# A change to a kernel

A Trainium2 kernel in Tile. Each change is traced through the code before it is run; then its result is given, and at the end why.

## The inputs

From the reference program:

~~~python
D_MODEL = 1024
BATCH = 1
SEQ = 1024
DEPTH = 2
DEC_BATCH = 8
DEC_SEQ = 8
PAST_LEN = 1024
PAGE_SIZE = 128
CONV_DIM = D_MODEL // 2
CONV_WIDTH = 31
SB_HEADS = 8
SB_HEAD_DIM = 64
SB_DIM = SB_HEADS * SB_HEAD_DIM
SB_BIAS_INIT = -6.0
Q_BLOCK = 128
SC_DIM = D_MODEL // 2
SC_WIDTH = 3
POOL_DIM = D_MODEL // 2
POOL_WINDOWS = (2, 4, 8, 16)
POOL_GROUP = POOL_DIM // len(POOL_WINDOWS)
POOL_MAX = max(POOL_WINDOWS)
FFN_DIM = ((-(-8 * D_MODEL // 3) + 255) // 256) * 256
N_EVEN = (DEPTH + 1) // 2
N_ODD = DEPTH // 2
EPS = 1e-6
kernel_name = "hybrid_conformer_stickbreak_shortconv_pool_decode_step"
~~~

The reference program's inputs, by name, type and shape:

~~~text
x_prompt: float32 [1, 1024, 1024]
x_sample: float32 [8, 8, 1024]
cache_k: float32 [1, 80, 128, 8, 64]
cache_v: float32 [1, 80, 128, 8, 64]
state_conformer: float32 [1, 8, 30, 512]
state_shortconv: float32 [1, 8, 2, 512]
state_pool: float32 [1, 8, 15, 512]
page_table: int32 [8, 8]
norm_mix_g: float32 [2, 1024]
norm_ffn_g: float32 [2, 1024]
norm_final_g: float32 [1024]
w_in_even: float32 [1, 1024, 2560]
conv_a_w: float32 [1, 31, 512]
conv_a_b: float32 [1, 512]
ln_a_g: float32 [1, 512]
ln_a_b: float32 [1, 512]
sb_bias: float32 [1, 8]
w_out_even: float32 [1, 1024, 1024]
w_in_odd: float32 [1, 1024, 2048]
conv_c_w: float32 [1, 3, 512]
pool_w: float32 [1, 4, 128, 128]
pool_scale: float32 [1, 512]
w_out_odd: float32 [1, 1024, 1024]
w_ffn_in: float32 [2, 1024, 5632]
w_ffn_out: float32 [2, 2816, 1024]
~~~

## The kernel

This version passes the check below. Parts that the changes do not touch are left out, as marked.

~~~python
from contextlib import ExitStack
import concourse.bass as bass
import concourse.tile as tile
from concourse import mybir
from concourse._compat import with_exitstack
from concourse.masks import make_identity
F = mybir.dt.float32
FR = mybir.dt.float32r
I32 = mybir.dt.int32
AF = mybir.ActivationFunctionType
OP = mybir.AluOpType
PSUM = bass.MemoryType.PSUM
DRAM = bass.MemoryType.DRAM
D = 1024
SEQ = 1024
NS = 64
T = SEQ + NS
KC = D // 128
# ... lines 19 to 26 left out
class Grp:
    def __init__(self, c0, c1, *runs):
        self.c0, self.c1, self.n, self.runs = c0, c1, c1 - c0, runs
        self.blocks = [(a + i * w, a + i * w + w) for _, k, w, a in runs for i in range(k)]
        self.t0, self.t1 = c0 // 128, -(-c1 // 128)
        self.cs = slice(c0, c1)
HALF = 512
GA = Grp(0, HALF, (0, 1, 512, 0))
GB = Grp(HALF, T, (0, 2, 288, 0))
GT = Grp(0, T, (0, 1, 512, 0), (1, 2, 288, 512))
# ... lines 37 to 40 left out
def trunk_kernel(ctx, tc, x_prompt, x_sample, cache_k, cache_v, state_conformer, state_shortconv, state_pool,
# ... lines 42 to 46 left out
    consts = ctx.enter_context(tc.tile_pool(name="consts", bufs=1))
    wpool = ctx.enter_context(tc.tile_pool(name="wpool", bufs=3))
# ... lines 49 to 53 left out
    x1 = [x1p.tile([128, 2, GB.n], FR, name=f"x1_{c}") for c in range(KC)]
# ... lines 55 to 66 left out
    ss = consts.tile([128, 1152], F, name="ss")
    pool.memset(ss, 0.0)
    rr = consts.tile([128, T], F, name="rr")
    rstd = consts.tile([128, 9], F, name="rstd")
    nw = consts.tile([128, 2, 9], F, name="nw")
    hb = hpool.tile([128, KC, T], F, name="hb")
    park = dram.tile([128, KC, T], F, name="park")
# ... lines 74 to 76 left out
    def add_load(src, kt):
        loads.append((src, kt))
        return len(loads) - 1
    def in_load(w, c0):
        return add_load(w.rearrange("(k p) n -> p k n", p=128)[:, :, c0:c0 + 128], 8)
    def add_in(w, c0):
        seq.append((in_load(w, c0), None, 0))
    def add_out(w, g, o):
        seq.append((add_load(w.rearrange("(k p) n -> p k n", p=128)[:, 2 * g:2 * g + 2, o * 512:o * 512 + 512], 2),
                    None, 0))
    def add_ffn(l, plain, both=True):
        for g in range(NF // 2):
            for f in (2 * g, 2 * g + 1):
# ... lines 90 to 92 left out
                else:
                    a = in_load(w_ffn_in[l], f * 128), in_load(w_ffn_in[l], FFN + f * 128)
                    seq.extend(a + (r,) for r in range(4))
# ... lines 96 to 103 left out
    EVEN = [(j, c) for c in range(4) for j in (0, 1, 2, 3)] + [(4, c) for c in range(4)]
# ... lines 105 to 111 left out
    ODD = [(j, c) for c in range(4) for j in (3, 1, 2, 0)]
# ... lines 113 to 119 left out
    stage, hls = {}, {}
    nxt = [0, 0]
    def w_load(upto):
        while nxt[0] < min(upto, len(loads)) and nxt[0] - 4 not in stage:
            i = nxt[0]
            src, kt = loads[i]
            stage[i] = wpool.tile([128, 1024], F, name="stage", bufs=4)
            sp.dma_start(stage[i].rearrange("p (k n) -> p k n", k=kt), src)
# ... lines 128 to 132 left out
    def w_split(upto):
        while nxt[1] < min(upto, len(seq)):
# ... lines 135 to 139 left out
            if b is None:
                st = stage.pop(a)
                act.activation(hl[:, 0], st, AF.Copy)
                for c in (lo, hi):
                    pool.tensor_tensor(hl[:, 1, c], st[:, c], f32(hl[:, 0, c]), op=OP.subtract)
                hls[i] = hl.rearrange("p s (k n) -> p s k n", k=loads[a][1])
            else:
# ... lines 147 to 149 left out
                sa, sb = sums["a"], sums["b"]
                def cut(hl=hl, src=None):
                    for c, x in zip((lo, hi), src):
                        act.activation(hl[:, 0, c], x, AF.Copy)
                        pool.tensor_tensor(hl[:, 1, c], x, f32(hl[:, 0, c]), op=OP.subtract)
                if r == 0:
                    todo = [lambda: dve.tensor_tensor(sb, su[:, lo], su[:, hi], op=OP.add),
                            lambda: dve.tensor_tensor(sa[:, hi], sg[:, lo], su[:, lo], op=OP.subtract),
                            lambda cut=cut: (dve.tensor_tensor(sa[:, lo], sb, sg[:, lo], op=OP.subtract),
                                     cut(src=(sa[:, lo], sa[:, hi])))]
                    if thin[0]:
                        parts_.extend(todo)
# ... lines 162 to 164 left out
                else:
                    while parts_:
                        parts_.pop(0)()
                    if r == 2:
                        sums["c"] = sums["p"].tile([128, 512], F, name="sum_c")
                        dve.tensor_tensor(sums["c"], sg[:, hi], sa[:, lo], op=OP.subtract)
                    cut(src=(sb, sg[:, lo]) if r == 1 else (su[:, hi], sg[:, hi]) if r == 2 else (sums["c"],))
# ... lines 172 to 175 left out
    wj = [0]
    def w_next(live=0):
        j = wj[0]
        wj[0] += 1
# ... lines 180 to 182 left out
    def mm3(g, acc, wh, wl, x, first, last):
        for s, (w, xi) in enumerate(((wh, 0), (wh, 1), (wl, 0))):
            for b, (c0, c1) in enumerate(g.blocks):
                xs, o = (x, 0) if not isinstance(x, tuple) else (x[0], 0) if c0 < x[2] else (x[1], x[2])
                pe.matmul(acc[:, b, :c1 - c0], w, xs[:, xi, c0 - o:c1 - o],
                          start=first and s == 0, stop=last and s == 2)
    def split(dst, src, g=None):
        if g is None:
            act.activation(dst[:, 0], src, AF.Copy)
            dve.tensor_tensor(dst[:, 1], src, f32(dst[:, 0]), op=OP.subtract)
        else:
            act.activation(dst[:, 0], src, AF.Copy, scale=g)
            dve.scalar_tensor_tensor(dst[:, 1], src, g, f32(dst[:, 0]), op0=OP.mult, op1=OP.subtract)
    def add_squares(g, src, first):
        if first:
            act.activation(ss[:, g.cs], src, AF.Square)
            return
        t = tmp()
        act.activation(t[:, :g.n], src, AF.Square)
        pool.tensor_tensor(ss[:, g.cs], ss[:, g.cs], t[:, :g.n], op=OP.add)
    def norm_cols(ps, count, t0, t1):
        m = ps()
        c = slice(t0, t1)
        for t in range(t0, t1):
            pe.matmul(m[:, t:t + 1], ss[:, t * 128:t * 128 + 128], ones[:, 0:1], start=True, stop=True)
        r = rstd[:, c]
        act.activation(r, m[:, c], AF.Sqrt, bias=eps, scale=1.0 / count)
        dve.tensor_scalar(nw[:, 0, c], m[:, c], 1.0 / count, EPS, op0=OP.mult, op1=OP.add)
# ... lines 211 to 213 left out
        dve.tensor_scalar(nw[:, 1, c], nw[:, 1, c], -0.5, 1.5, op0=OP.mult, op1=OP.add)
        dve.tensor_tensor(r, r, nw[:, 1, c], op=OP.mult)
    def norm_a(g, ps, count, dg=None):
        norm_cols(ps, count, g.t0, g.t1)
        k = g.t1 - g.t0
        dg = tmp() if dg is None else dg
# ... lines 220 to 223 left out
    def spread(g, ps, src, scale):
        for c0 in range(0, g.n, 512):
            c1 = min(c0 + 512, g.n)
            m = ps()
            pe.matmul(m[:, :c1 - c0], ones, src[:, c0:c1], start=True, stop=True)
            act.activation(rr[:, g.c0 + c0:g.c0 + c1], m[:, :c1 - c0], AF.Copy, scale=scale)
    def norm_b(g, ps, dg):
        spread(g, ps, dg, 1.0)
    def scaled(g, dst, acc):
        for a, d, r in parts(g, acc, dst, rr[:, g.cs]):
            dve.tensor_tensor(d, a, r, op=OP.mult)
    def added(g, dst, acc):
        for a, d in parts(g, acc, dst):
            dve.tensor_tensor(d, a, d, op=OP.add)
    post = []
    late = []
    def flush():
        todo = post + late
        post.clear()
        late.clear()
        for f in todo:
            f()
    K0 = list(range(KC))
    def block(g, a, h, x, ks=K0, mid=None, slot=None):
        for i, k in enumerate(ks):
            if i == 4 and mid:
                mid()
# ... lines 251 to 264 stand in the diff
    def bg():
        while flow:
            try:
                next(flow[0])
                return
            except StopIteration:
                flow.pop(0)
    def drain():
        while flow:
            for piece in flow[0]:
                assert piece is not None
            flow.pop(0)
    def run_in(g, accs, x, evacs, hooks, ks=K0, tail=(lambda: None,) * 2):
        a0, a1 = pair(g, accs, x, K0, hooks)
        evacs[0](a0)
        evacs[1](a1)
        for i, e in enumerate(evacs[2:]):
            h = w_next()
            a = accs()
            end = i == len(evacs) - 3
            block(g, a, h, x, ks if end else K0, flush)
            if end:
                tail[0]()
            e(a)
            if end:
                tail[1]()
        flush()
# ... lines 292 to 295 left out
    def prep(g, x, n, gain, squares=False):
        o, i = x[n][:, :, :g.n], hb[:, n, g.cs]
        act.activation(o[:, 0], i, AF.Copy, scale=gain)
        if squares:
            add_squares(g, i, n == 0)
        lowq.append(lambda: dve.scalar_tensor_tensor(o[:, 1], i, gain, f32(o[:, 0]), op0=OP.mult, op1=OP.subtract))
    def mix_operand(g, x, ks):
        for c in ks:
            split(x[c][:, :, :g.n], hb[:, c, g.cs])
            sp.dma_start(hb[:, c, g.cs], park[:, c, g.cs])
    def run_out(g, accs, x, gcol, ks=K0, slot=lambda: None, then=None):
        then = then or (g, x)
# ... lines 308 to 314 stand in the diff
            slot()
            h = w_next()
            a = accs()
            block(g, a, h, x, ks, slot=slot)
# ... lines 319 to 328 stand in the diff
    def norm_hooks(g, ps, count=D, at=(4, 6)):
        box = {}
        def fa():
            box["d"] = norm_a(g, ps, count)
        return {at[0]: [fa], at[1]: [lambda: norm_b(g, ps, box["d"])]}
    def out_block(g, a, h, i, hh, first=True, last=True):
        for k in range(2):
            mm3(g, a, h[:, 0, k, i * 128:i * 128 + 128], h[:, 1, k, i * 128:i * 128 + 128], hh[:, k],
                first and k == 0, last and k == 1)
    def out_both(g, accs, hh, fin, slot, ready=lambda: None):
        a, h = {}, {}
        for n0 in (0, 4):
            for n, part in ((0, 0), (1, 0), (2, 0), (0, 1), (1, 1), (3, 0), (2, 1), (3, 1)):
                if (n, part) == (0, part):
                    h[part] = w_next(part)
                    if part and n0 == 0:
                        ready()
                if part == 0:
                    a[n] = accs()
                out_block(g, a[n], h[part], n, hh[part], part == 0, part == 1)
                if part:
                    fin(n0 + n, a[n])
                if (n0, part) == (0, 0) and n < 2:
                    flush()
                    if n == 0:
                        continue
                slot()
    def run_ffn(g, accs, ps, hidp, x, last, sig=False, slot=lambda: None, forms=None, plain=NF,
# ... lines 357 to 381 left out
        def ev_u(f, a):
            if done:
# ... lines 384 to 386 left out
                late.append(lambda: split(dst, t[:, :n]))
# ... lines 388 to 391 left out
        def gated(f, t, u):
            dst = to_hid(f)
            def fin():
                (dve if both and f == NF - 1 else pool).tensor_tensor(t[:, :n], t[:, :n], u[:, :n], op=OP.mult)
                late.append(lambda: split(dst, t[:, :n]))
            post.append(fin)
        def one(f, which):
            h = w_next()
            a = accs()
            block(g, a, h, x, K0[4:] + K0[:4] if done else K0, slot=slot)
            flush()
            ev_g(a) if which == 0 else ev_u(f, a)
            slot()
        def strassen(f):
            w2 = n // 2
            def prod(acc, h, i, b):
                for k in range(4):
                    xk = forms[b](k)
                    for s, (wi, xi) in enumerate(((0, 0), (0, 1), (1, 0))):
                        pe.matmul(acc[:, :w2], h[:, wi, i, k], xk[:, xi], start=k == 0 and s == 0,
                                  stop=k == 3 and s == 2)
            def add(out, acc, x):
                dve.tensor_tensor(out, acc[:, :w2], x, op=OP.add)
            a, b = slice(0, w2), slice(w2, n)
            X, h = accs(), w_next()
            prod(X[:, 0], h, 0, "t2")
            prod(X[:, 1], h, 1, "t3")
            flush()
            slot()
            Y, h = accs(), w_next()
# ... lines 422 to 425 left out
            Z, h = accs(), w_next()
            prod(Z[:, 0], h, 0, "t4")
            add(U[:, a], X[:, 0], G_[:, a])
            add(U[:, b], X[:, 1], U[:, a])
            add(P[:, b], Y[:, 0], U[:, b])
            add(G_[:, b], Y[:, 0], U[:, a])
            prod(Z[:, 1], h, 1, "b21")
            W, h = accs(), w_next()
            prod(W[:, 0], h, 0, "b22")
            add(P[:, a], Z[:, 0], U[:, b])
            add(G_[:, a], Z[:, 1], G_[:, a])
            add(G_[:, b], W[:, 0], G_[:, b])
            act.activation(G_[:, :n], G_[:, :n], AF.Silu)
            gated(f, P, G_)
            slot()
        for q in range(G + 1):
            if q < G:
                for f in (2 * q, 2 * q + 1):
                    if f >= plain:
# ... lines 445 to 447 left out
                        continue
                    if f == 0 and not done:
                        run_in(g, accs, x, [ev_g, lambda a: ev_u(0, a)], norm_hooks(g, ps))
                        slot()
                        continue
# ... lines 453 to 458 left out
            if q == G:
                flush()
                flush()
                last(hid.pop(q - 1))
            elif q:
                hh = hid.pop(q - 1)
                for o in range(2):
# ... lines 466 to 468 left out
                    for i in range(4):
                        a = accs()
# ... lines 471 to 474 left out
                        if o == 0 and i == 1:
                            flush()
                        slot()
    pt = consts.tile([1, 64], I32, name="pt")
    def page_to(t, src, j):
        r = sp.value_load(pt[0:1, j:j + 1], min_val=0, max_val=cache_k.shape[1] - 1)
        sp.dma_start(t, src[0, bass.ds(r, 1)].rearrange("o t h d -> (o t) (h d)"))
# ... lines 482 to 484 left out
    early = consts.tile([128, 8], F, name="early")
# ... lines 486 to 489 left out
    def attention_constants():
# ... lines 491 to 501 left out
        dve.tensor_tensor(early, ij, ip, op=OP.is_lt)
# ... lines 503 to 506 left out
    x1a = [x1ap.tile([128, 2, GA.n], FR, name=f"x1a_{c}") for c in range(KC)]
    pstack = ExitStack()
    mp = pstack.enter_context(tc.tile_pool(name="mp", bufs=2, space=PSUM))
    accstack = ExitStack()
    accbox = {}
    def acc_pool(g, bufs):
        accstack.close()
        accbox["p"] = accstack.enter_context(tc.tile_pool(name=f"acc{g.c0}_{g.n}", bufs=bufs, space=PSUM))
        accbox["g"] = g
    def accs():
        return accbox["p"].tile([128, len(accbox["g"].blocks), 512], F, name="acc")
    def ms():
        return mp.tile([128, 512], F, name="m")
# ... lines 520 to 524 left out
    aall = hb[:, 0:4]
    ststack = ExitStack()
    st = ststack.enter_context(tc.tile_pool(name="start", bufs=1, side="right"))
    pr1 = st.tile([128, 128], F, name="pr1")
    pr2 = st.tile([128, 128], F, name="pr2")
# ... lines 530 to 532 left out
    def load_x(hf, t):
        c = slice(hf * 512, hf * 512 + 512)
        xt[hf, t] = st.tile([128, D // 2], F, name="xt", bufs=10)
# ... lines 536 to 543 left out
    for src, c0, n in ((norm_ffn_g.rearrange("l (c p) -> (l c) p", p=128), FFNG, 16),
# ... lines 545 to 550 left out
        sp.dma_start(pr2[c0 - 124:c0 - 124 + n], src)
    sp.dma_start(pr1[:124], conv_a_w[0].rearrange("j (c p) -> (j c) p", p=128))
    m = ms()
    pe.transpose(m[:, 0:16], pr2[:16], ident[:16, :16])
    dve.tensor_copy(par[:, MIXG:MIXG + 16], m[:, 0:16])
    def rest():
        m = ms()
        pe.transpose(m[:, 0:124], pr1[:124], ident[:124, :124])
        pe.transpose(m[:, 124:192], pr2[:68], ident[:68, :68])
        dve.tensor_copy(par[:, 0:MIXG], m[:, 0:MIXG])
        dve.tensor_copy(par[:, FFNG:192], m[:, FFNG:192])
    def feed(g, x, c):
        hf, cc = divmod(c, 4)
        for t0 in range(g.t0, g.t1, 4):
            m = ms()
# ... lines 566 to 576 left out
        low(0 if c == KC - 1 else 1)
# ... lines 578 to 581 left out
    hooks = {c - 3: [lambda c=c: feed(GA, x1a, c)] for c in range(3, KC)}
    hooks[5] = [rest]
    a0, a1 = pair(GA, accs, x1a, K0, hooks)
    raw = [tmp(), tmp()]
    for a, o in parts(GA, a0, raw[0]):
        act.activation(o, a, AF.Copy)
    for a, o in parts(GA, a1, raw[1]):
# ... lines 589 to 596 left out
    held = {}
    rowp = {}
    def rescaled(g, t, a):
        if a is None:
            dve.tensor_tensor(t[:, :g.n], t[:, :g.n], rr[:, g.cs], op=OP.mult)
        else:
            scaled(g, t[:, :g.n], a)
    def ev_av(g, c):
        def f(a, t=None):
            held["v"] = tmp() if t is None else t
            rescaled(g, held["v"], a)
        return f
    def ev_ag(g, c):
        def f(a, s=None):
            t, s = held.pop("v"), tmp() if s is None else s
            rescaled(g, s, a)
            act.activation(s[:, :g.n], s[:, :g.n], AF.Sigmoid)
            o = aall[:, c]
            pool.tensor_tensor(o[:, g.cs], t[:, :g.n], s[:, :g.n], op=OP.mult)
            def g2():
                if g is GA:
                    act.activation(halo[:, c], o[:, HALF - (CW - 1):HALF], AF.Copy)
                else:
                    crow = rowp["crow"]
                    m = ms()
# ... lines 622 to 628 left out
                glu_done.add((g.c0, c))
            post.append(g2)
        return f
    def rows_out(g, src, dst_p, dst_s, hp):
        kt = tmp().rearrange("p (t c) -> p t c", t=5)
        m = ms()
        for t in range(4):
            pe.transpose(m[:, t * 128:t * 128 + 128], src[:, t * 128:t * 128 + 128], ident)
        act.activation(kt[:, 0:4], m.rearrange("p (t c) -> p t c", t=4), AF.Copy)
        if g is GB:
            m = ms()
            pe.transpose(m[:64, 0:128], src[:, 512:576], ident)
# ... lines 641 to 643 left out
        if g is GB:
# ... lines 645 to 647 left out
    def ev_k(g, hp):
        def f(a):
            scaled(g, kall[:, hp, g.cs], a)
            post.append(lambda: rows_out(g, kall[:, hp, g.cs], k_p, k_s, hp))
        return f
    def ev_v(g, hp):
        def f(a):
            t = tmp()
            scaled(g, t[:, :g.n], a)
            post.append(lambda: rows_out(g, t, v_p, v_s, hp))
        return f
    OFF = 5
    def conv_a(ep, cp):
        g, last = GA, []
        for c in range(4):
            while (g.c0, c) not in glu_done:
                yield None
            a = aall[:, c, g.cs]
# ... lines 666 to 670 left out
            def otap(j):
                t = a2 if j == 0 else ep.tile([128, HALF], F, name="tapb", bufs=2)
                act.activation(t, ext[:, j:j + HALF], AF.Copy, scale=pc(CONVW + j * 4 + c))
                if j:
                    pool.tensor_tensor(a2, a2, t, op=OP.add)
            yield 1
            for j in range(OFF, CW):
                w, i = pc(CONVW + j * 4 + c), ext[:, j:j + HALF]
                if j == OFF:
                    dve.tensor_scalar(acc, i, w, pc(CONVB + c), op0=OP.mult, op1=OP.add)
                else:
                    dve.scalar_tensor_tensor(acc, i, w, acc, op0=OP.mult, op1=OP.add)
# ... lines 683 to 688 left out
            last.append(lambda a=a, acc=acc, a2=a2: dve.tensor_tensor(a, acc, a2, op=OP.add))
# ... lines 690 to 692 left out
    def conv_b(ep, cp):
# ... lines 694 to 700 left out
        for c in range(4):
            assert (GB.c0, c) in glu_done
            a, s = aall[:, c, HALF:SEQ], tok(aall[:, c, SEQ:T])
# ... lines 704 to 710 left out
            def tap(o, i, j):
                w = pc(CONVW + j * 4 + c)
                if j == 0:
                    dve.tensor_scalar(o, i, w, pc(CONVB + c), op0=OP.mult, op1=OP.add)
                else:
                    dve.scalar_tensor_tensor(o, i, w, o, op0=OP.mult, op1=OP.add)
            taps = par[:, CONVW + c:CONVW + 4 * CW:4][:, None, :].to_broadcast([128, 8, CW])
            def steps(q0):
# ... lines 719 to 721 left out
                dve.tensor_reduce(new[:, q0:q0 + 2], p, axis=mybir.AxisListType.X, op=OP.add)
# ... lines 723 to 725 left out
            for j in range(CW):
                tap(acc, ext[:, j:j + HALF], j)
                if j % 2 == 0:
                    continue
                if j // 2 == LATE - 1:
                    if c < 3:
                        load_state(c + 1)
                    m = ms()
                    for i in range(2):
                        pe.transpose(m[:, i * 120:i * 120 + 120], stc[c][:120, i], ident[:120, :120])
                    act.activation(es[:, :, 0:CW - 1], m[:, 0:240].rearrange("p (b r) -> p b r", b=8), AF.Copy)
                if j // 2 >= LATE and todo:
                    steps(todo.pop(0))
                yield 1
            act.activation(a, acc, AF.Copy)
            act.activation(s, new.rearrange("p q b -> p b q"), AF.Identity, bias=pc(CONVB + c))
            yield 1
# ... lines 743 to 759 stand in the diff
            yield 1
        dg = norm_a(g, ms, 512)
        yield 1
        yield 1
        spread(g, ms, dg, 1.0)
# ... lines 765 to 778 stand in the diff
        i0, i1 = g.t0, g.t0 + 4
        NKEY = 128 * i1
        units = [(h, i) for h in range(8) for i in range(i1 - 1, i0 - 1, -1)]
        with ExitStack() as es_:
            pa = es_.enter_context(tc.tile_pool(name=f"pa{g.c0}", bufs=1))
            zp = es_.enter_context(tc.tile_pool(name=f"zp{g.c0}", bufs=1, space=PSUM, side="right"))
            op_ = es_.enter_context(tc.tile_pool(name=f"op{g.c0}", bufs=1, space=PSUM, side="right"))
            qz = [pa.tile([128, HALF], FR, name=f"qz{i}") for i in range(2)]
            for i in range(2):
                pool.memset(f32(qz[i][64 - 64 * i:128 - 64 * i]), 0.0)
            kt_, qa, vrow, small = {}, {}, {}, []
            def operands(h):
# ... lines 791 to 794 left out
                ks, qs = kall[r, hp, 0:NKEY], qall[r, hp, g.c0:g.c0 + HALF]
                small.append(lambda: act.activation(k[r], ks, AF.Copy))
                small.append(lambda: act.activation(q[r], qs, AF.Copy))
                for c in range(0, NKEY, 512):
                    small.append(lambda c=c: dve.tensor_tensor(k[o, c:c + 512], ks[:, c:c + 512],
                                                               f32(k[r, c:c + 512]), op=OP.subtract))
                small.append(lambda: act.activation(q[o], qs, AF.Copy))
                small.append(lambda: dve.tensor_tensor(qz[hh][r], qs, f32(q[r]), op=OP.subtract))
# ... lines 803 to 806 left out
            def s1(u):
# ... lines 808 to 812 left out
                z = zp.tile([128, 1 if g is GA else 2, 512], F, name="z2")
                for b in range(nb):
                    for s, q in enumerate((qa[h], qz[h % 2])):
# ... lines 816 to 818 left out
                be = bt[u] = pa.tile([128, NKEY], F, name="be", bufs=2)
# ... lines 820 to 833 left out
            def s3(u):
# ... lines 835 to 837 left out
                for j0 in range(0, i + 1, 4):
                    n = min(4, i + 1 - j0)
                    m = ms().rearrange("p (j n) -> p j n", j=4)
# ... lines 841 to 857 left out
            for u in range(len(units) + 3):
# ... lines 859 to 864 left out
                if g is GB:
# ... lines 866 to 877 left out
    def sample():
        units = [(bp, kb, b2) for bp in range(4) for kb in range(3) for b2 in range(2)]
        kpages = [(2 * bp + b2) * 8 + 3 * kb + i for bp, kb, b2 in units for i in range((3, 3, 2)[kb])]
        NK = 1032
        NB = (384, 384, 264)
        with ExitStack() as es_:
            sa = es_.enter_context(tc.tile_pool(name="sa", bufs=1))
# ... lines 885 to 888 left out
            def load_k(upto):
                while len(kst) < min(upto, 64):
                    j = kpages[len(kst)]
                    kst[j] = sa.tile([128, 512], F, name="kst", bufs=KP)
                    page_to(kst[j], cache_k, j)
            qb = sa.tile([128, 2, 576], FR, name="qb")
            pool.memset(f32(qb), 0.0)
            vnew = sa.tile([128, 512], F, name="vnew")
            pool.memset(vnew[64:128], 0.0)
            sp.dma_start(vnew[0:64], v_s.rearrange("a b q h d -> (a b q) (h d)"))
            def fill_q(bp):
                t = qb.rearrange("p b (h x) -> p b h x", h=4)
                for hh in range(2):
# ... lines 902 to 905 left out
                    dve.tensor_tensor(o[1], i, f32(o[0]), op=OP.subtract)
            vst, nv = {}, [0]
            def load_v(upto):
                while nv[0] < min(upto, 32):
                    i = nv[0]
                    nv[0] += 1
                    vst[i] = sa.tile([128, 2, 512], F, name="vst", bufs=2)
                    for k in range(2):
                        page_to(vst[i][:, k], cache_v, 2 * i + k)
            z, zs, bet, qf, kth = {}, {}, {}, {}, {}
            def trans(u, pr, i):
# ... lines 917 to 919 left out
                if i == 0:
                    load_k(kpages.index(j) + n)
                    kth[u, pr] = sa.tile([128, 2, 2, 384], FR, name="kth", bufs=2)
                t = kth[u, pr]
                if True:
                    m = ms()
# ... lines 926 to 930 left out
                    dve.tensor_tensor(t[:, 1, i, :n * 128], m[:, :n * 128], f32(h), op=OP.subtract)
                if i and pr:
                    load_k(kpages.index(j) + n + KP)
                if i and kb == 2:
# ... lines 935 to 937 left out
                    dve.tensor_tensor(t[:, 1, :, 256:264], new, f32(t[:, 0, :, 256:264]), op=OP.subtract)
# ... lines 939 to 949 left out
            def score_b(u):
# ... lines 951 to 953 left out
                if b2 == 0:
                    zs[bp] = sa.tile([128, 384], F, name="zs")
                r = slice(64 * b2, 64 * b2 + 64)
                act.activation(zs[bp][r, :n], zu[64:128, :n], AF.Copy)
                dve.tensor_tensor(zs[bp][r, :n], zu[0:64, :n], zs[bp][r, :n], op=OP.add)
                if b2 == 1:
                    if kb == 0:
                        bet[bp] = sa.tile([128, NK], F, name="bet")
                        qf[bp] = sa.tile([128, NK], F, name="qf")
                    o = 384 * kb
                    act.activation(bet[bp][:, o:o + n], zs[bp][:, :n], AF.Sigmoid, scale=0.125, bias=brow[:, 0:1])
                    act.activation(qf[bp][:, o:o + n], zs[bp][:, :n], AF.Sigmoid, scale=-0.125, bias=brow[:, 1:2])
            wx, wts, osum = {}, {}, {}
            def weights(bp):
                b, q = bet[bp], qf[bp]
                new = q[:, 1024:NK][:, ::-1]
                dve.tensor_tensor(b[:, 1024:], b[:, 1024:], early, op=OP.mult)
                dve.tensor_tensor_scan(new, new, late8[:, ::-1], 1.0, op0=OP.mult, op1=OP.max)
                for c, i in ((slice(512, 1024), q[:, 1024:1025]), (slice(0, 512), q[:, 512:513])):
                    past = q[:, c][:, ::-1]
                    dve.tensor_tensor_scan(past, past, ones[:, 0:1].to_broadcast([128, 512]), i, op0=OP.mult,
                                           op1=OP.mult)
                    yield
            def weights_b(bp):
                b, q = bet[bp], qf.pop(bp)
                dve.tensor_tensor(b[:, 0:NK - 1], b[:, 0:NK - 1], q[:, 1:NK], op=OP.mult)
                wx[bp] = sa.tile([128, 128], F, name="wx")
                dve.memset(wx[bp], 0.0)
                for b2 in range(2):
# ... lines 983 to 996 stand in the diff
                bp, b2, k = vpages[i]
                if k == 0:
                    osum[bp] = op_.tile([64, 512], F, name="o")
                o = osum[bp]
                load_v(i // 2 + 1)
                pe.matmul(o, wts[bp][:, k, 64 * b2:64 * b2 + 64], vst[i // 2][:, k % 2], start=k == 0, stop=False)
                if k % 2:
                    vst.pop(i // 2)
                    load_v(i // 2 + 3)
                if k < 7:
                    return
                pe.matmul(o, wts[bp][:, 8, 64 * b2:64 * b2 + 64], vnew, start=False, stop=True)
                ob = tmp()[:64, 0:512]
                act.activation(ob, o, AF.Copy)
                def fin():
                    m = ms()
                    b = 2 * bp + b2
                    for hp in range(4):
                        pe.matmul(m[:, hp * 16:hp * 16 + 16], ob[:, hp * 128:hp * 128 + 128],
                                  sel[:64, hp * 16:hp * 16 + 16], start=True, stop=True)
                    mv = m[:, 0:64].rearrange("p (h r) -> p h r", h=4)
                    for hh in range(2):
                        act.activation(qall[hh * 64:hh * 64 + 64, :, SEQ + 8 * b:SEQ + 8 * b + 8],
                                       mv[hh * 64:hh * 64 + 64, :, hh * 8:hh * 8 + 8], AF.Copy)
                fins.append(fin)
            load_k(KP)
            steps = [(u, pr) for u in range(len(units)) for pr in range(2)]
            chain = {}
            pvq = []
# ... lines 1026 to 1033 left out
            while s < len(steps) or chain or pvq or fins:
                todo = fins[:] + chain.pop(s, [])
# ... lines 1036 to 1044 left out
                if pvq:
                    pvq.pop(0)()
                if s < len(steps):
                    yield 2
                if s < len(steps):
                    u, pr = steps[s]
                    bp, kb, b2 = units[u]
                    score(u, pr)
                    if pr:
                        score_b(u)
                    if (kb, b2, pr) == (2, 1, 1):
                        if bp < 3:
# ... lines 1057 to 1066 stand in the diff
                yield 2
    def in_proj(g, x, first, slot):
        evs = [(ev_av, ev_ag, ev_q, ev_k, ev_v)[j](g, c) for j, c in EVEN]
        for i in range(first, len(evs)):
            h = w_next()
            a = accs()
            if i == first and first:
                box = {}
                block(g, a, h, x, mid=lambda: box.setdefault("d", norm_a(g, ms, D)))
                held_back = a
                continue
            elif i == first + 1 and first:
                block(g, a, h, x)
                norm_b(g, ms, box["d"])
                evs[first](held_back)
                evs[i](a)
# ... lines 1083 to 1093 stand in the diff
            yield None
        with tc.tile_pool(name="conv", bufs=1) as ep, \
                tc.tile_pool(name="cacc", bufs=1, space=PSUM, side="right") as cp:
            yield from conv_a(ep, cp)
        yield from conv_norm(GA)
        while "B" not in phase:
            yield None
        yield from attention(GA)
    flow.append(flow_ab())
    turn = [0]
    def slot_a():
        t, turn[0] = turn[0] - 6, turn[0] + 1
        if 0 <= t < 2 * KC and t % 2 == 0:
            feed(GB, x1, t // 2)
        if t == 2 * KC + 3:
            phase["d"] = norm_a(GB, ms, D)
        if t == 2 * KC + 6:
            norm_b(GB, ms, phase.pop("d"))
# ... lines 1112 to 1130 left out
    def flow_c():
        yield from attention(GB)
        kstack.close()
        with tc.tile_pool(name="convb", bufs=1) as ep, \
                tc.tile_pool(name="caccb", bufs=1, space=PSUM, side="right") as cp:
            conv, attn = conv_b(ep, cp), sample()
            some, wait = True, False
            while some:
                some = False
                piece = next(attn, 0)
                if piece != 1:
                    wait = not wait
                    if wait or not piece:
                        some = next(conv, 0) != 0
                some = some or piece != 0
                yield 1
        yield from conv_norm(GB)
    flow.append(flow_c())
    mix_operand(GA, x1, K0)
    run_out(GA, accs, x1, FFNG, slot=bg)
    def last_a(hh):
        drain()
        for o in range(2):
            h = w_next()
            for i in range(4):
                n = o * 4 + i
                a = accs()
# ... lines 1158 to 1161 left out
    run_ffn(GA, accs, ms, hidp, x1, last_a, sig=True, slot=bg, both=False)
    hstack.close()
    acc_pool(GB, 3)
    run_out(GB, accs, x1, FFNG)
    tstack, r1stack = ExitStack(), ExitStack()
    sq = list(range(KC))
# ... lines 1168 to 1172 left out
    def to_mixer(hh):
        assert not sq and not jobs
        def ready():
# ... lines 1176 to 1178 left out
            x1 = [(x1[c], r1p.tile([128, 2, GB.n], FR, name=f"x1t_{c}"), HALF) for c in range(KC)]
            tmpbox[:] = [tstack.enter_context(tc.tile_pool(name="tmps", bufs=3, side="right")), 1152]
        def fin(n, a):
            added(GB, hb[:, n, GB.cs], a)
            sp.dma_start(park[:, n, GB.cs], hb[:, n, GB.cs])
            prep(GB, [x[1] for x in x1], n, pc(MIXG + 8 + n))
            add_squares(GB, hb[:, n, GB.cs], n == 0)
            low(2)
        out_both(GB, accs, hh, fin, slot_f, ready)
        low()
        assert not ahead
    def make_forms(g, fp, gcol):
        w2 = g.n // 2
        n1, n2 = slice(g.c0, g.c0 + w2), slice(g.c0 + w2, g.c1)
# ... lines 1193 to 1196 left out
        def normed(out, c, cs):
            dve.scalar_tensor_tensor(out, hb[:, c, cs], pc(gcol + c), rr[:, cs], op0=OP.mult, op1=OP.mult)
        def job(k):
# ... lines 1200 to 1203 left out
            def j2():
# ... lines 1205 to 1207 left out
                dve.tensor_tensor(t[:, l], b12, b11, op=OP.subtract)
                dve.tensor_tensor(u[:, l], b22, b12, op=OP.subtract)
                dve.tensor_tensor(t[:, r], b22, t[:, l], op=OP.subtract)
                dve.tensor_tensor(u[:, r], b21, t[:, r], op=OP.subtract)
                for o, x in zip(tt[k], (t, u)):
                    act.activation(o[:, 0], x[:, :g.n], AF.Copy)
                    pool.tensor_tensor(o[:, 1], x[:, :g.n], f32(o[:, 0]), op=OP.subtract)
# ... lines 1215 to 1226 left out
        for i, (a, b) in enumerate((("t1", "t2"), ("t3", "t4"))):
# ... lines 1228 to 1230 left out
    with tc.tile_pool(name="hid0b", bufs=2) as hidp:
        fstack = ExitStack()
        fp = sums["p"] = fstack.enter_context(tc.tile_pool(name="forms", bufs=1))
        forms, jobs = make_forms(GB, fp, FFNG)
        ahead = []
        def early():
            fstack.close()
            for n in range(KC):
                def f(n=n, x=x1[n]):
                    o, i, gain = x[:, :, :HALF], hb[:, n, GA.cs], pc(MIXG + 8 + n)
                    act.activation(o[:, 0], i, AF.Copy, scale=gain)
                    lowq.append(lambda: dve.scalar_tensor_tensor(o[:, 1], i, gain, f32(o[:, 0]), op0=OP.mult,
                                                                 op1=OP.subtract))
                    low(2)
                ahead.append(f)
        def slot_f():
            if ahead:
                return ahead.pop(0)()
            if not jobs or wj[0] < jstart:
# ... lines 1250 to 1253 left out
        jstart = wj[0] + 3
        run_ffn(GB, accs, ms, hidp, x1, to_mixer, slot=slot_f, forms=forms, plain=PLAIN, free=early)
    acc_pool(GT, 2)
    UX = 15 + SEQ
    with tc.tile_pool(name="mx", bufs=1) as mx:
# ... lines 1259 to 1282 left out
        def ev_xv(c):
            def f(a):
# ... lines 1285 to 1287 left out
                def f2():
# ... lines 1289 to 1294 left out
                    m = ms()
                    pe.transpose(m[:, 0:16], st2[:16, 0, c * 128:c * 128 + 128], ident[:16, :16])
                    act.activation(es[:, :, 0:2], m[:, 0:16].rearrange("p (b r) -> p b r", b=8), AF.Copy)
                    m = ms()
# ... lines 1299 to 1305 left out
                    for j in range(3):
                        w = pc(SCWT + j * 4 + c)
                        for o, i in ((y[:, 0:SEQ], ext[:, j:j + SEQ]), (tok(y[:, SEQ:T]), es[:, :, j:j + 8])):
                            if j == 0:
                                dve.tensor_scalar(o, i, w, None, op0=OP.mult)
                            else:
                                dve.scalar_tensor_tensor(o, i, w, o, op0=OP.mult, op1=OP.add)
                post.append(f2)
# ... lines 1314 to 1367 left out
        evs = [(ev_gb, ev_gc, ev_xv, ev_u)[j](c) for j, c in ODD]
        KS = [4, 5, 6, 7, 0, 1, 2, 3]
        xa, xb = [x[0] for x in x1], [x[1] for x in x1]
        hooks = norm_hooks(GT, ms)
        hooks[6].append(lambda: split(pwp, pws))
        run_in(GT, accs, x1, evs, hooks, ks=KS,
               tail=(lambda: mix_operand(GA, xa, KS[:1]), lambda: mix_operand(GA, xa, KS[1:7])))
# ... lines 1375 to 1384 left out
    sums["p"] = fstack.enter_context(tc.tile_pool(name="sums1", bufs=1))
# ... lines 1386 to 1388 left out
    def normed(out, c, cs, view=lambda ap: ap):
# ... lines 1390 to 1428 left out
    a0, a1 = pair(GA, accs, xa, KS, {})
# ... lines 1430 to 1439 left out
        block(GA, a, h, xa, KS, slot=slot_b)
        out_fin(GA, n, a)
    assert not todo_b
    with tc.tile_pool(name="fab", bufs=1) as ep:
# ... lines 1444 to 1455 left out
    fp = fstack.enter_context(tc.tile_pool(name="forms1", bufs=1))
# ... lines 1457 to 1474 left out
    def free_a():
        def piece(o, i):
# ... lines 1477 to 1499 left out
        jobs.extend(lambda k=k: job(k) for k in range(4))
        seam.extend(jobs.pop(0) for _ in range(2))
# ... lines 1502 to 1510 left out
    def channel1(g, last, side, free, plain, x):
# ... lines 1512 to 1514 left out
        def slot():
# ... lines 1516 to 1530 left out
        run_ffn(g, accs, ms, hidp1, x, end, slot=slot, forms=dict(form_views(g.n // 2), ready=ready), plain=plain,
                free=free, hw=GB.n, both=g is GA)
# ... lines 1533 to 1538 left out
    def rows_a():
        gh = []
        for i in range(2):
            gh.append(fp.tile([128, 2 * GB.n], F, name=f"xs{2 + i}")[:, 0:512])
# ... lines 1543 to 1561 left out
    YB = ((0, 256), (256, 576))
    def to_y(hh):
# ... lines 1564 to 1570 left out
        def item(q):
            blk, n = divmod(q, 8)
            c0, c1 = YB[blk]
# ... lines 1574 to 1580 left out
            c0, c1 = c0 + HALF, c1 + HALF
# ... lines 1582 to 1642 left out
def kernel(**inputs):
# ... lines 1644 to 1650 left out
    for name in _INS:
        a = _np.ascontiguousarray(inputs[name])
        arrays[f"in_{name}_dram"] = a
        args.append(nc.dram_tensor(f"in_{name}_dram", a.shape, _mybir.dt.from_np(a.dtype), kind="ExternalInput").ap())
    for i, (shape, dtype) in enumerate(_OUTS):
        dt = _mybir.dt.from_np(_np.dtype(dtype))
        args.append(nc.dram_tensor(f"out_{i}_dram", shape, dt, kind="ExternalOutput").ap())
# ... lines 1658 to 1661 left out
~~~

## The check

Each version is built for the chip and then run in the instruction-level simulator with its race detector on. The run must end, and the outputs must be finite and agree with the reference within bounds. A version can fail by a data race, a semaphore race, a deadlock, NaN or inf, wrong values, a read of memory that it has not written, or a refusal by the build. The simulator fills memory that was never written with NaN and refuses most reads of bytes that still belong to an earlier tile. Tile gives a tile its slot at its first write; tiles of one tag take their slots in the order in which the code first writes them, while other ready work may be reordered; a deadlock over slots is found when the kernel is built.

## Change 1, to the kernel above

~~~diff
--- before.py
+++ after.py
@@ -251,14 +251,20 @@
             if slot and i in (2, 4, 6):
                 slot()
             mm3(g, a, h[:, 0, k], h[:, 1, k], x[k], k == ks[0], k == ks[-1])
-    def pair(g, accs, x, ks, hooks, slot=None):
+    def pair(g, accs, x, ks, hooks, slot=None, skew=0, early=None):
         st = ((accs(), w_next()), (accs(), w_next(1)))
-        for i, k in enumerate(ks):
-            for a, h in st:
-                mm3(g, a, h[:, 0, k], h[:, 1, k], x[k], k == ks[0], k == ks[-1])
+        for i in range(KC + skew):
+            for (a, h), j in zip(st, (i, i - skew)):
+                if 0 <= j < KC:
+                    k = ks[j]
+                    mm3(g, a, h[:, 0, k], h[:, 1, k], x[k], j == 0, j == KC - 1)
+            if early and i == KC - 1:
+                early(st[0][0])
+            if i < skew:
+                continue
             for f in hooks.get(k, []):
                 f()
-            if slot and i < KC - 1:
+            if slot and j < KC - 1:
                 slot()
         return st[0][0], st[1][0]
     flow = []
@@ -308,7 +314,7 @@
         def fin(n, a):
             added(g, hb[:, n, g.cs], a)
             add_squares(g, hb[:, n, g.cs], n == 0)
-        a0, a1 = pair(g, accs, x, ks, {}, slot)
+        a0, a1 = pair(g, accs, x, ks, {ks[0]: [flush]}, slot)
         fin(0, a0)
         fin(1, a1)
         for n in range(2, 6):
@@ -319,10 +325,11 @@
             fin(n, a)
         slot()
         a0, a1 = pair(g, accs, x, K0, {k: [lambda k=k: prep(*then, k, pc(gcol + k)), lambda: low(0)]
-                                       for k in range(6)}, slot)
+                                       for k in range(6)}, slot, skew=2, early=lambda a: fin(6, a))
         w_split(wj[0] + 3)
         for n, a in ((6, a0), (7, a1)):
-            fin(n, a)
+            if n == 7:
+                fin(n, a)
             prep(*then, n, pc(gcol + n))
             low(1)
         low()
@@ -743,17 +750,18 @@
     def conv_norm(g):
         n, cs = g.n, g.cs
         for i in range(3):
-            pool.tensor_tensor(ss[:, cs], ss[:, cs] if i else aall[:, 0, cs], aall[:, i + 1, cs], op=OP.add)
+            dve.tensor_tensor(ss[:, cs], ss[:, cs] if i else aall[:, 0, cs], aall[:, i + 1, cs], op=OP.add)
         for _ in range(4):
             yield 1
         spread(g, ms, ss[:, cs], 1.0 / 512)
         yield 1
         for c in range(5):
             if c < 4:
-                pool.tensor_tensor(aall[:, c, cs], aall[:, c, cs], rr[:, cs], op=OP.subtract)
+                dve.tensor_tensor(aall[:, c, cs], aall[:, c, cs], rr[:, cs], op=OP.subtract)
             if c:
                 add_squares(g, aall[:, c - 1, cs], c == 1)
-            yield 1
+            if g is GB or c % 2 or c == 4:
+                yield 1
             if g is GB:
                 yield 1
         for _ in range(3):
@@ -765,14 +773,15 @@
         yield 1
         for c in range(5):
             if c < 4:
-                pool.tensor_tensor(aall[:, c, cs], aall[:, c, cs], rr[:, cs], op=OP.mult)
+                dve.tensor_tensor(aall[:, c, cs], aall[:, c, cs], rr[:, cs], op=OP.mult)
             if c:
                 y = aall[:, c - 1, cs]
                 t = tmp()
                 act.activation(t[:, :n], y, AF.Sigmoid, scale=pc(LNG + c - 1), bias=pc(LNB + c - 1))
                 act.activation(y, y, AF.Identity, scale=pc(LNG + c - 1), bias=pc(LNB + c - 1))
-                pool.tensor_tensor(y, y, t[:, :n], op=OP.mult)
-            yield 1
+                dve.tensor_tensor(y, y, t[:, :n], op=OP.mult)
+            if g is GB or c % 2 or c == 4:
+                yield 1
             if g is GB:
                 yield 1
     def attention(g):
@@ -983,14 +992,20 @@
                     c = 8 * (2 * bp + b2)
                     act.activation(wx[bp][64 * b2:64 * b2 + 64, c:c + 8], b[64 * b2:64 * b2 + 64, 1024:], AF.Copy)
             def weights_t(bp):
-                b = bet.pop(bp)
-                t = wts[bp] = sa.tile([128, 9, 128], F, name="wts")
-                for c0, n in ((0, 4), (4, 4), (8, 1)):
-                    m = ms()
+                def part(c0, n):
+                    if c0 == 0:
+                        wts[bp] = sa.tile([128, 9, 128], F, name="wts")
+                    t, m = wts[bp], ms()
                     for c in range(n):
-                        src = b[:, (c0 + c) * 128:(c0 + c) * 128 + 128] if c0 < 8 else wx.pop(bp)
+                        src = bet[bp][:, (c0 + c) * 128:(c0 + c) * 128 + 128] if c0 < 8 else wx.pop(bp)
                         pe.transpose(m[:, c * 128:c * 128 + 128], src, ident)
                     act.activation(t[:, c0:c0 + n], m[:, :n * 128].rearrange("p (c r) -> p c r", r=128), AF.Copy)
+                def rest():
+                    part(4, 4)
+                    part(8, 1)
+                    bet.pop(bp)
+                part(0, 4)
+                return [rest]
             fins = []
             vpages = [(bp, b2, k) for bp in range(4) for b2 in range(2) for k in range(8)]
             def pv(i):
@@ -1057,10 +1072,11 @@
                             fill_q(bp + 1)
                         w = weights(bp)
                         for d, f in ((1, lambda w=w: next(w)), (2, lambda w=w: next(w)),
-                                     (3, lambda bp=bp: weights_b(bp)), (5, lambda bp=bp: weights_t(bp))):
+                                     (3, lambda bp=bp: weights_b(bp))):
                             chain.setdefault(s + d, []).append(f)
-                        chain.setdefault(s + 6, []).append(
-                            lambda bp=bp: pvq.extend(lambda i=i: pv(i) for i in range(16 * bp, 16 * bp + 16)))
+                        chain.setdefault(s + (4 if bp < 3 else 5), []).append(
+                            lambda bp=bp: pvq.extend(weights_t(bp) + [lambda i=i: pv(i)
+                                                                      for i in range(16 * bp, 16 * bp + 16)]))
                 if pvq:
                     pvq.pop(0)()
                 s += 1
@@ -1083,11 +1099,13 @@
                 for j in range(2):
                     evs[j](None, raw[j])
             else:
-                block(g, a, h, x, slot=slot)
+                rest = g is GA and i == len(evs) - 1
+                block(g, a, h, x, slot=None if rest else slot)
                 flush()
                 evs[i](a)
+                if rest:
+                    continue
             slot()
-        flush()
     phase = {}
     def flow_ab():
         while "start" not in phase:
~~~

### Trace

1. The diff, in order.
 - `pair`: new `skew` and `early`; touches the two `acc` tiles, the weights `h`, `x[k]`, hooks and slots.
 - `run_out`, first pair: hook `{ks[0]: [flush]}`. Last pair: `skew=2`, `early=lambda a: fin(6, a)`; the later `fin` runs only for n == 7.
 - `conv_norm`: pool to dve on `aall`, `ss`, `rr`; fewer yields for GA.
 - `weights_t`: split into `part(0,4)` and `rest`; tags `wts`, `bet`, `wx`, `m`.
 - `sample` schedule: `weights_t` moves from s+5 to s+4 (s+5 for bp 3) and joins the `pvq` extension.
 - `in_proj`: GA's last block has no slots, and the closing `flush()` is gone.

2. `pair` with skew 0. `zip(st, (i, i))` gives both accumulators j = i, with k = ks[i]. The start flag is j == 0 and the stop flag j == 7, the same as k == ks[0] and k == ks[-1]. The test `i < skew` is never true, hooks use that k, and slots run for j < 7. The initial pair with `feed` hooks at c-3 therefore still writes `x1a[c]` at least two trips before its use.

3. `pair` with skew 2, trips 0 to 9.
 - Trips 0 and 1: only a0, j = 0 and 1; j for a1 is negative; then `continue`.
 - Trip 2: a0 takes x[2], a1 takes x[0]; k ends as 0, so hook 0 runs.
 - Trip 7: a0 takes x[7] with stop, a1 takes x[5]; `early` runs `fin(6, a0)`; then hook 5.
 - Trips 8 and 9: a0 skipped, a1 takes x[6] and x[7] with stop; no hooks, since the table ends at 5; slot after trip 8 only.
 Each accumulator gets eight k values, one start group and one stop. Slots total seven, as before.

4. Does a hook's `prep` overwrite an operand that a matmul still needs? `prep` writes `x[n][:, :, :g.n]`, and `then` defaults to `(g, x)`. Hook k runs when a1 has used x[k], and a0 used it two trips earlier. x[6] and x[7] are rewritten only after `pair` returns. The order of trips closes it, with Tile placing the WAR waits.

5. Does `fin(6, a0)` read a bank that PE is writing? a0 and a1 are separate `accs()` tiles, each [128, blocks, 512] fp32, so each block is a whole 2 KiB bank. The Trainium skill's PSUM page makes a collision a matter of the same bank and quadrant; a0 has had its stop matmul, and Tile orders the DVE read after it. `prep` for n = 6 follows `pair`, so `hb[:,6]` already holds the sum. The guard `if n == 7` prevents a second addition, and `ss` still receives eight squares with `first` only at n == 0.

6. Removed `flush()`: which posts wait longer? EVEN ends with (4,3), so the pending post is `rows_out(g, t, v_p, v_s, 3)` from `ev_v`. It reads `t`, a `tmp()` tile, transposes into `ms()`, and outputs V rows.
 - GA: the last trip evaluates and takes `continue` without a slot. The next block printed is in `in_proj` for GB, whose ordinary path runs `block` with three slots and then `flush()`. In the interior of the loop a V tile already survives one slot plus three in the block, so this wait is shorter in slots.
 - GB: `rest` is false, the trailing `slot()` remains, then comes `mix_operand(GA, ...)` and `run_out`. The hook at ks[0] runs after the first k and before `slot()`.

7. Does a V reader run before its writer in the code? `attention(GB)` and `sample()` sit in `flow_c`, appended just before `mix_operand`, and `bg` first advances it from `run_out`'s slot, after the hook's flush. That covers `vnew` from `v_s`. For GA, `attention(GA)` comes after `conv_norm(GA)`. That norm yields 4, 1, 3, 3, 2 and more times, about sixteen; `conv_a`'s chunk 3 cannot begin until GLU c = 3 is flushed at trip 14. About twenty slots follow before the GB blocks. Three GB slots before the flush are unlikely to reach head 6's V. The V loads and lines 1112-1130 are left out, so this is closed by count rather than by one printed line.

8. Four slots are lost in GA. With first = 2 the slot total is 1 + 15·4 = 61. `slot_a` needs turn 28 for `norm_b(GB)`, since t = 22 is turn minus 6. The feeds and the norm are met.

9. `conv_norm` on DVE. All operands are SBUF fp32 over 128 partitions from partition 0, so the two inputs start in one quadrant and the hang rule of the Trainium skill's VectorE page does not apply. At c = 1 ACT overwrites `ss` after `spread` read it through PE; tracked dependencies order that. Could the GA spread rewrite `rr` before GA's V evacuations use it? The four yields before `spread` are unchanged, and GA has fewer slots, so the write moves no earlier against the evacuations. Fewer yields come only after the spread.

10. `weights_t` timing. Let s0 be the (2,1,1) step of bp. The generator advances at s0+1 and s0+2, covering both scans; `weights_b` runs at s0+3; `part(0,4)` at s0+4, so b is final and `wx` filled. `rest` enters `pvq` ahead of the sixteen `pv` calls and fills columns 4 to 8 before any `pv` reads `wts[bp]`. Closures bind bp as a parameter.

11. Slots of `wts`, one buffer. Extensions come every 12 steps, and two pops per step give 24 against 17 entries. The previous bp's `pv` readers have all been issued when the next `part(0,4)` writes, so the slot frees.

12. Slot of `bet`, one buffer. The next bp's units take steps s0+1 to s0+4, and `score_b` writes the new `bet` at s0+4. In that step the chain entry runs first, then the printed `if pvq: pvq.pop(0)()` pops `rest` because the queue was empty, and only then comes `score_b`. All old readers precede the new first write. For bp 3 no next `bet` exists, and the loop condition keeps running while `chain` or `pvq` hold work.

13. Names: `rest` and `early` are local in each new use. The outer `rest` hook and the `early` mask keep their bindings.

14. Weighing: no printed line yields a fault. The riskiest new access is the postponed `rows_out` of the last V, closed for GB by the hook that precedes the first `slot()` and for GA by the `flush()` after GB's first block. Next is `bet`'s single slot, closed by the pop of `rest` before `score_b`. The forecast is a pass, with some doubt left by the unseen lines around the GA to GB hand-over.

Verdict before the run: it passes the check (chance of passing: 82 in 100).

### Result

The version passed the check. It also gave the right result on a Trainium2 chip.

## Why change 1 passed

A near version deadlocked:

~~~text
DeadlockException: Deadlock detected!
Tile bet_6716 (needed by I-6718, InstActivation from kernel.py::970) is waiting for a slot of tag 'bet' (without tag= or offset=, a tile's tag is its name) of pool 'sa' (bufs=1); all of that tag's slots are held by bet_5906.
Tile m_6786 (needed by I-6787, InstMatmult from kernel.py::998) is waiting for a slot of tag 'm' (without tag= or offset=, a tile's tag is its name) of pool 'mp' (bufs=2); all of that tag's slots are held by m_6732, m_6746.
[cut]
~~~

From that version to this one (the hunks that bear on the fault; 7 others are left out):

~~~diff
--- before.py
+++ after.py
@@ -998,5 +1001,10 @@
                         pe.transpose(m[:, c * 128:c * 128 + 128], src, ident)
                     act.activation(t[:, c0:c0 + n], m[:, :n * 128].rearrange("p (c r) -> p c r", r=128), AF.Copy)
-                return [lambda: part(0, 4), lambda: part(4, 4), lambda: part(8, 1)]
+                def rest():
+                    part(4, 4)
+                    part(8, 1)
+                    bet.pop(bp)
+                part(0, 4)
+                return [rest]
             fins = []
             vpages = [(bp, b2, k) for bp in range(4) for b2 in range(2) for k in range(8)]
@@ -1067,5 +1075,5 @@
                                      (3, lambda bp=bp: weights_b(bp))):
                             chain.setdefault(s + d, []).append(f)
-                        chain.setdefault(s + 5, []).append(
+                        chain.setdefault(s + (4 if bp < 3 else 5), []).append(
                             lambda bp=bp: pvq.extend(weights_t(bp) + [lambda i=i: pv(i)
                                                                       for i in range(16 * bp, 16 * bp + 16)]))
~~~

The place most likely to break is the tag `bet` in pool `sa`, which has one slot. Call s0 the step of `(kb, b2, pr) == (2, 1, 1)`. The next bp's first `score_b` with `b2 == 1` comes at s0+4 and writes the new `bet`.

The near version queued `part(0, 4), part(4, 4), part(8, 1)` at `s + 5`. In code, its transposes of the old `bet` therefore came after that write and were interleaved with other users of the two `m` slots. The message shows this: `bet_6716`, needed by an InstActivation, waits for `bet_5906`, and `m_6786` waits behind `m_6732` and `m_6746`. I-6787 is one of the late transposes: the message puts it at line 998, and the near version's first hunk begins at that line with `pe.transpose`. The two holders are likely score-path tiles stuck behind the sigmoid; the message is cut and does not say which instructions use them.

Here `s + (4 if bp < 3 else 5)` runs `part(0, 4)` at s0+4, and `return [rest]` puts both other parts in one entry. The first `if pvq: pvq.pop(0)()` of that step takes `rest` before `score_b`. Every reader of the old `bet` is thus coded before the new first write. For bp 3 no later `bet` exists.

The starting kernel also read at `s + 5`, but issued all three parts in a row from the chain. With no other users of the two `m` slots ahead of or between the parts in that step, the slot likely came free there. The rule is the page's: a tag's tiles are first written in code order, and a slot cycle is found at build.

The trace in hindsight. Step 12 decided it: it places the last reads of the old `bet`, in `rest`, ahead of `score_b` at s0+4. The near version's message shows that this order matters.

Step 11 is false in "Extensions come every 12 steps": from bp 2 to bp 3 it is 13, because bp 3 uses `s + 5`. The 17 entries still drain first. For the same reason step 10's "`part(0,4)` at s0+4" holds only for bp 0 to 2; for bp 3 it is s0+5, which is still after `weights_b`. Step 12's "The next bp's units take steps s0+1 to s0+4" fits only the first two of its six units, which are the ones its argument needs.

Step 7 is false in "About twenty slots follow": after the flush at trip 14 there is 1 slot, trips 15 to 18 give 16, and trip 19 gives none, so 17.

Step 7 also rested on left-out lines and on a count, although `while "B" not in phase` is a printed gate before `attention(GA)`. Step 12 relies on unprinted lines that run `todo`. The pass settles the doubt over the GA to GB hand-over for this run.

To carry over. When the reads of a one-slot tile are moved into a queue, count the step of the last queued read against the step of the next first write of that tag. Check also whether other users of a shared PSUM tag fall between the queued pieces.
